# A change to a kernel

A Trainium2 kernel in raw Bass. Each change is traced through the code before it is run; then its result is given, and at the end why.

## The inputs

From the reference program:

~~~python
D_MODEL = 1024
BATCH = 1
SEQ = 1024
DEPTH = 1
MLA_HEADS = 8
MLA_NOPE = 64
MLA_ROPE = 32
MLA_V = 64
MLA_QK = MLA_NOPE + MLA_ROPE
MLA_Q_RANK = 256
MLA_KV_RANK = 128
RET_HEADS = 4
RET_DK = 64
RET_DV = 128
CHUNK = 128
Q_BLOCK = 128
D_FF = 4 * D_MODEL
ROPE_BASE = 10000.0
EPS = 1e-5
MLA_WIDTH = MLA_HEADS * MLA_V
RET_WIDTH = RET_HEADS * RET_DV
MIX_WIDTH = MLA_WIDTH + RET_WIDTH
ALPHA = (2.0 * DEPTH) ** 0.25
BETA = (8.0 * DEPTH) ** -0.25
IN_SPLITS = (MLA_Q_RANK, MLA_KV_RANK, MLA_ROPE,
             RET_HEADS * RET_DK, RET_HEADS * RET_DK, RET_WIDTH, RET_WIDTH)
IN_WIDTH = sum(IN_SPLITS)
IN_OFFSETS = tuple(int(v) for v in np.cumsum(IN_SPLITS)[:-1])
CHUNK_2 = 64
MEM_LEN = 256
EPS_2 = 1e-6
DA_HEADS = 4
DA_QK_DIM = D_MODEL // 16
DA_V_DIM = 2 * DA_QK_DIM
DA_QK_COLS = DA_HEADS * 2 * DA_QK_DIM
DA_WIDTH = DA_HEADS * DA_V_DIM
GLA_HEADS = 4
GLA_K_DIM = D_MODEL // 16
GLA_V_DIM = D_MODEL // 8
GLA_QK_COLS = GLA_HEADS * GLA_K_DIM
GLA_GATE_RANK = 16
def setup_inputs(seed=0):
    out = dict(first_inputs(seed))
    for name, value in second_inputs(seed + 1).items():
        if name != "x":
            out[name + "_2"] = value
    return out
def setup_inputs(seed=0):
    import zlib
    import numpy as np
    out = dict(_drawn_inputs(seed))
    spreads = {}
    factors = {'mla_q_norm': 8.0,
     'w_uq': 3.151,
     'mla_kv_norm': 5.114,
     'ret_gn_g': 4.909,
     'ret_gn_b': 5.673,
     'da_q_norm_2': 3.379,
     'da_k_norm_2': 3.148,
     'da_out_norm_2': 3.391,
     'gla_out_norm_2': 3.862,
     'norm_cross_2': 5.33,
     'norm_mem_2': 7.755,
     'cross_q_norm_2': 6.221,
     'cross_k_norm_2': 8.0,
     'b_group_2': 47.416,
     'b_expert_2': 33.08,
     'norm_ffn_2': 8.0}
    for name, (base, spread) in spreads.items():
        noise = np.random.default_rng([zlib.crc32(name.encode()), seed]).standard_normal(out[name].shape)
        drawn = base * np.exp(spread * noise) if base else spread * noise
        out[name] = __import__('jax').numpy.asarray(drawn.astype(out[name].dtype))
    for name, factor in factors.items():
        out[name] = (out[name] * factor).astype(out[name].dtype)
    return out
~~~

## The kernel

This version passes the check below. Parts that the changes do not touch are left out, as marked.

~~~python
import itertools
import math
from contextlib import ExitStack
import numpy as np
import concourse.bass as bass
from concourse import mybir
F32 = mybir.dt.float32
F32R = mybir.dt.float32r
I32 = mybir.dt.int32
U32 = mybir.dt.uint32
BF16 = mybir.dt.bfloat16
ALU = mybir.AluOpType
# ... lines 13 to 23 left out
def const_table():
# ... lines 25 to 31 left out
    parts = {
        "ident": np.eye(128),
        "one": np.ones((128, 128)),
# ... lines 35 to 54 left out
class Sig:
# ... lines 56 to 59 left out
    def up(self):
        self.n += self.by
        return self.h
# ... lines 63 to 67 left out
    def close(self):
        assert all(h is not self.h for h, _ in self.pool)
        self.pool.append((self.h, self.n))
# ... lines 71 to 77 left out
    def wait_ge(self, h, v):
        if v > self.seen.get(id(h), 0):
            self.eng.wait_ge(h, v)
            self.seen[id(h)] = v
def program(nc, X, out, cst, scr):
    ctx = ExitStack()
    with ctx:
# ... lines 85 to 91 left out
        ST = ctx.enter_context(nc.sbuf_tensor("ST", [128, 1280], F32))
        PS = ctx.enter_context(nc.psum_tensor("PS", [128, 8, 512], F32))
        pe, dve, act, gps, sp = nc.tensor, nc.vector, nc.scalar, nc.gpsimd, nc.sync
        P, V, A, G, S = Waits(pe), Waits(dve), Waits(act), Waits(gps), Waits(sp)
        p_pool, v_pool, a_pool, g_pool, d_pool, f_pool = (Pool(new_sem) for _ in range(6))
        def by_pe(name):
            return Sig(p_pool, name)
        def by_dve(name):
            return Sig(v_pool, name)
        def by_act(name):
            return Sig(a_pool, name)
# ... lines 103 to 106 left out
        def close(*sigs):
            for s_ in sigs:
                s_.close()
        def fetched(name):
            return Sig(f_pool, name, 16)
        vs, as_, gs = by_dve("dve_step"), by_act("act_step"), by_pool("pool_step")
        area = [ExitStack(), None]
        ctx.callback(lambda: area[0].close())
        def layout(*parts, rows=None, tail=()):
            area[0].close()
# ... lines 117 to 122 left out
        def slot(i, n=1):
            if i < 2:
                return XR[:, i * SL:(i + n) * SL]
            return area[1][:, (i - 2) * SL:(i - 2 + n) * SL]
        def C(name):
            a, n = CONSTS[name]
            return CT[:, a:a + n]
        def mm(o, pairs, start=True, stop=True):
            for n, (l, r) in enumerate(pairs):
                ins = pe.matmul(o, l, r, start=(start and n == 0), stop=(stop and n == len(pairs) - 1), skip_group_check=True)
            return ins
# ... lines 134 to 138 left out
        def tr(o, i):
            k = i.shape[0]
            return pe.transpose(o, i, C("ident")[0:k, 0:k])
# ... lines 142 to 163 left out
        bank = [(vs.h, 0)] * 8
# ... lines 165 to 167 left out
        cols_pe, posr_ok, cols_ok = by_pe("cols_pe"), by_dve("posr_ok"), by_dve("cols_ok")
        lam_ok, cs_ok, ang_ok, sin_ok = by_dve("lam_ok"), by_dve("cs_ok"), by_dve("ang_ok"), by_act("sin_ok")
        c_in, cst2_in = landed("c_in"), landed("cst2_in")
        CST1 = sum(CONSTS[n_][1] for n_ in ("ident", "one", "inv"))
        nl_ok, nl_mm, nlam_ok = by_dve("nl_ok"), by_pe("nl_mm"), by_dve("nlam_ok")
        w_ada, b_ada = X["w_ada"][0], X["b_ada"][0]
        ADA_SLOT = [(slot(5 + n).rearrange("p (k n) -> p k n", k=8),
                     w_ada[:, 512 * n:512 * n + 512].rearrange("(p k) n -> p k n", p=128)) for n in range(4)]
        ada_in = [landed(f"ada_in{n}") for n in range(4)]
# ... lines 177 to 204 left out
        ce, cs = st("ce", 8), st("cs", 8)
# ... lines 206 to 216 left out
        le_ok, ce_ok = by_act("le_ok"), by_act("ce_ok")
        def sp_x(a, b):
            for t in range(a, b):
                sp.dma_start(XRES[:, t, :], x_in[:, t, :]).then_inc(x_t[t].up(), 16)
        def sp_setup():
            sp.dma_start(cc, X["c"][0].rearrange("(p k) -> p k", p=128)).then_inc(c_in.up(), 16)
            sp_x(0, 2)
# ... lines 224 to 233 stand in the diff
            act.activation(ce, cc, ACT.Exp, scale=-1.0).then_inc(ce_ok.up(), 1)
        def act_lambda():
            A.wait_ge(*lam_ok[1])
            act.activation(le, ls, ACT.Exp).then_inc(le_ok.up(), 1)
        def act_angles():
            A.wait_ge(*ang_ok[1])
            act.activation(SIN[:, :, :], RA, ACT.Sin).then_inc(sin_ok.up(), 1)
# ... lines 241 to 255 left out
        def pe_setup():
            P.wait_ge(*cst_in[1])
            P.wait_ge(*cols_in[len(VECS) + 5])
            tr(PS[:, 7, 0:75], ROWS[0:75, :])
            tr(PS[:, 7, 256:272], BROWS[0:16, :])
            P.wait_ge(*posr_ok[1])
            tr(PS[:, 7, 128:136], POSR).then_inc(cols_pe.up(), 1)
        epsc = st("epsc", 2)
        eps_ok = by_dve("eps_ok")
        def dve_condition():
            dve.memset(epsc[:, 0:1], EPS).then_inc(eps_ok.up(), 1)
            dve.memset(epsc[:, 1:2], EPS2).then_inc(eps_ok.up(), 1)
            V.wait_ge(*ce_ok[1])
# ... lines 269 to 272 left out
            dve.tensor_tensor(cs, ce, cc, ALU.mult).then_inc(cs_ok.up(), 1)
        def dve_setup():
# ... lines 275 to 277 left out
            dve.tensor_reduce(ls, lamp, AX, ALU.add).then_inc(lam_ok.up(), 1)
            V.wait_ge(*pos_in[1])
            dve.tensor_copy(POSR, POSI).then_inc(posr_ok.up(), 1)
        def dve_cols():
            V.wait_ge(*cols_pe[1])
            dve.tensor_copy(COLS, PS[:, 7, 0:75]).then_inc(vs.up(), 1)
            dve.tensor_copy(BCOLS, PS[:, 7, 256:272]).then_inc(vs.up(), 1)
            dve.tensor_copy(posf, PS[:, 7, 128:136]).then_inc(cols_ok.up(), 1)
        def dve_lambda():
            V.wait_ge(*le_ok[1])
            dve.tensor_scalar(nl1, le[:, 1:2], le[:, 0:1], -0.2, ALU.subtract, ALU.add).then_inc(nl_ok.up(), 1)
        def pe_lambda():
            P.wait_ge(*nl_ok[1])
            P.wait_ge(*cols_ok[1])
            mm(PS[:, 7, 0:1], [(C("one")[0:1, :], nl1)]).then_inc(nl_mm.up(), 1)
# ... lines 293 to 295 left out
        def dve_angles():
            V.wait_ge(*cst_in[1])
            V.wait_ge(*cols_ok[1])
            for t in range(8):
                dve.tensor_scalar(RA[:, t, :], C("inv"), posf[:, t:t + 1], None, ALU.mult).then_inc(vs.up(), 1)
# ... lines 301 to 309 left out
            dve.tensor_scalar(RA, RA, PI, -PI, ALU.min, ALU.max).then_inc(ang_ok.up(), 1)
            V.wait_ge(*ang_ok.last)
            dve.scalar_tensor_tensor(out=RK, in0=RA, scalar=-1.0, in1=RA, op0=ALU.mult,
                                     op1=ALU.max).then_inc(vs.up(), 1)
            V.wait_ge(*vs.last)
            dve.tensor_scalar(RK, RK, -1.0, math.pi / 2, ALU.mult, ALU.add).then_inc(ang_ok.up(), 1)
        sp_setup()
        act_setup()
# ... lines 318 to 327 stand in the diff
        mv = st("mv", 16).rearrange("p (t n) -> p t n", t=8)
        rst = st("rst", 8)
        lng_in, lnb_in, x0_ok = fetched("lng_in"), fetched("lnb_in"), by_pool("x0_ok")
        ab = {tag: [st(a + tag, 8) for a in ("A", "B", "osc")] for tag in ("1", "2")}
        A1, B1, _ = ab["1"]
        A2, B2, _ = ab["2"]
        def act_ln_std(t, var, std):
# ... lines 335 to 345 stand in the diff
                A.wait_ge(*fm_pe[n + 1])
                act.copy(XT[:, c, 512 * th:512 * th + 512], PS[:, n % 4, :]).then_inc(fm_ev.up(), 1)
# ... lines 348 to 361 stand in the diff
            for c in range(5, 8):
                act.activation(XT[:, c, :], XT[:, c, :], ACT.Identity, scale=A1[:, c:c + 1],
                               bias=B1[:, c:c + 1]).then_inc(fm_a.up(), 1)
            act_lambda()
# ... lines 366 to 379 stand in the diff
            P.wait_ge(*ln_done[4 * th + 4])
            if n >= 4:
                P.wait_ge(*fm_ev[n - 3])
            for u in range(4):
                ins = tr(PS[:, n % 4, 128 * u:128 * u + 128], XRES[:, 4 * th + u, 128 * c:128 * c + 128])
            ins.then_inc(fm_pe.up(), 1)
        def pe_mod():
            pe_mod_chunk(0)
# ... lines 388 to 406 stand in the diff
            else:
                V.wait_ge(*last)
                dve.scalar_tensor_tensor(out=o, in0=w, scalar=cs[:, k:k + 1], in1=o, op0=ALU.mult,
                                         op1=ALU.add).then_inc(done.up(), 1)
        def dve_ln_stats(t, var):
            V.wait_ge(*vs.last)
            for h in range(2):
                dve.bn_stats(bst[:, h, :], XRES[:, t, 512 * h:512 * h + 512]).then_inc(vs.up(), 1)
# ... lines 415 to 424 left out
        def dve_mod_cols(tag, g, b, sh, sc, ok):
            a1, b1, one_sc = ab[tag]
            V.wait_ge(*mod_ok.last)
# ... lines 428 to 430 left out
            dve.tensor_tensor(b1, b, one_sc, ALU.mult).then_inc(vs.up(), 1)
            V.wait_ge(*vs.last)
            dve.tensor_tensor(b1, b1, sh, ALU.add).then_inc(ok.up(), 1)
        def dve_mod():
            dve_condition()
            for t in range(8):
                V.wait_ge(*x_t[t][1])
                dve_ln(t, ln_var, ln_std, ln_done)
# ... lines 439 to 449 stand in the diff
            V.wait_ge(*fm_ev[16])
            for c in range(5):
                dve.tensor_scalar(XT[:, c, :], XT[:, c, :], A1[:, c:c + 1], B1[:, c:c + 1], ALU.mult,
                                  ALU.add).then_inc(fm_v.up(), 1)
            dve_lambda()
            dve_angles()
        def pool_mod():
            G.wait_ge(*mod_ok[1])
            gps.dma_start(bc(2), X["ln_in_g"].partition_broadcast(128)).then_inc(lng_in.up(), 16)
            gps.dma_start(bc(3), X["ln_in_b"].partition_broadcast(128)).then_inc(lnb_in.up(), 16)
        pe_mod()
        act_mod()
# ... lines 462 to 469 stand in the diff
        lr = st("lr", 16).rearrange("p (t n) -> p t n", t=8)
        TMP = slot(9)[:, 0:2048]
        KR = st("kr", 256).rearrange("p (t n) -> p t n", t=8)
        T1 = TMP[:, 256:384].rearrange("p (t n) -> p t n", t=8)
        T2 = TMP[:, 384:512].rearrange("p (t n) -> p t n", t=8)
        LW = kmajor(4, w_in[:, 0:416])
        lat_in, lat_mm, lat_sq = landed("lat_in"), by_pe("lat_mm"), by_act("lat_sq")
        lat_cp, lat_ms, lat_std, latn_ok, kr_ok = (by_dve("lat_cp"), by_dve("lat_ms"), by_act("lat_std"),
# ... lines 478 to 548 left out
        gt_in, modr_in = landed("gt_in"), landed("modr_in")
        aq_w, aq_mm, ar_ok = by_dve("aq_w"), by_pe("aq_mm"), by_dve("ar_ok")
# ... lines 551 to 564 left out
        def dve_ada_unit(u):
            if u >= 2:
                V.wait_ge(*aq_mm[u - 1])
            for k in range(8):
                V.wait_ge(*aq_in[k // 4][u + 1])
                dve_weighted(AS[u % 2], AQ[k // 4][:, k % 4, :], k, aq_w, aq_w.last)
        def pe_ada_unit(u):
# ... lines 572 to 577 left out
            mm(PS[64:65, ROW_BANK[t], 256 * h:256 * h + 256], [(C("one")[:, 0:1], AS[u % 2])]).then_inc(aq_mm.up(), 1)
# ... lines 579 to 582 left out
                V.wait_ge(*ab_in[t % 2][t // 2 + 1])
                dve.tensor_tensor(AROW[t % 2], PS[64:65, ROW_BANK[t], :], AROW[t % 2], ALU.add).then_inc(ar_ok.up(), 1)
        def pool_ada_row(t):
            G.wait_ge(*ar_ok[t + 1])
            gps.dma_start(mod_rows[:, 512 * t:512 * t + 512], AROW[t % 2]).then_inc(ar_out[t % 2].up(), 16)
        WQK, WV, WG = (kmajor(s, w_in[:, a:a + 512]) for s, a in ((7, 416), (8, 928), (6, 1440)))
        rqk_in, rv_in, rg_in = landed("rqk_in"), landed("rv_in"), landed("rg_in")
        def sp_ret():
# ... lines 591 to 597 stand in the diff
        sp_ret()
        sp_ada()
        pe_lat()
        act_lat()
        dve_lat()
        for t in range(3):
            pool_ada_row(t)
        bank[0], bank[1], bank[2], bank[3] = lat_cp[5], lat_cp[6], lat_cp[7], lat_cp[8]
        bank[5], bank[7] = ar_ok[2], nlam_ok[1]
        close(ln_var, ln_std, ab1_ok, lat_sq, lat_ms, lat_std)
# ... lines 608 to 621 left out
        r_qk, r_v, r_g, r_tq, r_tk, r_s, r_c, r_kv, r_in = (
            by_pe(n) for n in ("r_qk", "r_v", "r_g", "r_tq", "r_tk", "r_s", "r_c", "r_kv", "r_in"))
        rq_cp, rv_cp, rq_ev, rk_ev, r_eg, rs_std = (
            by_act(n) for n in ("rq_cp", "rv_cp", "rq_ev", "rk_ev", "r_eg", "rs_std"))
        r_rot, r_kz, r_sc, r_sta, r_xi, r_add, r_silu, sta0_ok, rs_var, rs_ok = (
            by_dve(n) for n in ("r_rot", "r_kz", "r_sc", "r_sta", "r_xi", "r_add", "r_silu", "sta0_ok", "rs_var", "rs_ok"))
        def sp_ada_rows():
# ... lines 629 to 632 left out
            sp.dma_start(GT1, mod_rows[0, 0:1024].partition_broadcast(128)).then_inc(gt_in.up(), 16)
            sp.dma_start(GT2, mod_rows[0, 3072:4096].partition_broadcast(128)).then_inc(gt_in.up(), 16)
            sp.dma_start(MODR, mod_rows[0, 1024:3072].rearrange("(k p) -> k p", p=128)).then_inc(modr_in.up(), 16)
# ... lines 636 to 647 left out
        def pe_ret():
            P.wait_ge(*cst2_in[1])
            for t in range(8):
# ... lines 651 to 664 left out
                for h in range(4):
                    ins = tr(PS[0:64, 3, 128 * h:128 * h + 128], RQK[:, 64 * h:64 * h + 64])
                ins.then_inc(r_tq.up(), 1)
                P.wait_ge(*(rk_ev[t] if t else bank[4]))
                for h in range(4):
                    ins = tr(PS[0:64, 4, 128 * h:128 * h + 128], RQK[:, 256 + 64 * h:320 + 64 * h])
# ... lines 671 to 698 left out
        def act_ret():
            A.wait_ge(*cst2_in[1])
            A.wait_ge(*kr_ok[1])
            for t in range(8):
                A.wait_ge(*r_qk[t + 1])
                A.wait_ge(*r_rot[t])
                act.copy(QK, PS[:, 0, :]).then_inc(rq_cp.up(), 1)
# ... lines 706 to 708 left out
                act.copy(VT, PS[:, 1, :]).then_inc(rv_cp.up(), 1)
                A.wait_ge(*r_tq[t + 1])
                A.wait_ge(*r_c[t])
                act.copy(QKT[:, 0:512], PS[0:64, 3, :]).then_inc(rq_ev.up(), 1)
                A.wait_ge(*r_tk[t + 1])
                act.copy(QKT[:, 512:1024], PS[0:64, 4, :]).then_inc(rk_ev.up(), 1)
# ... lines 715 to 723 left out
        def dve_ret():
# ... lines 725 to 730 left out
            for t in range(8):
# ... lines 732 to 738 left out
                dve.tensor_tensor(h4(KZ), h4(RQK[:, 256:512]), b4(C("zet"), 64), ALU.mult).then_inc(r_kz.up(), 1)
# ... lines 740 to 743 left out
                dve.tensor_tensor(SC, PS[:, 5, :], C("dec"), ALU.mult).then_inc(r_sc.up(), 1)
# ... lines 745 to 747 left out
                dve.tensor_tensor(s4, s4, b4(C("gc")[0:64, :], 128, 64), ALU.mult).then_inc(vs.up(), 1)
# ... lines 749 to 752 left out
                dve.tensor_tensor(o3, h4(PS[:, 6, :]), b4(C("xi"), 128), ALU.mult).then_inc(r_xi.up(), 1)
# ... lines 754 to 780 left out
        bank[0], bank[1], bank[2], bank[3] = rq_cp[8], rv_cp[8], r_silu[8], r_sta[8]
        bank[4], bank[5], bank[6], bank[7] = rk_ev[8], r_sc[8], r_xi[8], r_add[8]
        close(lat_mm, fm_pe, r_g, r_tq, r_tk, r_s, r_c, r_kv, rq_cp, rv_cp, rq_ev, rk_ev, r_eg)
        close(r_rot, r_kz, r_sc, r_xi, sta0_ok)
# ... lines 785 to 799 left out
        lt_pe, lt_ev = by_pe("lt_pe"), by_act("lt_ev")
        ro_n, ro_ok = by_act("ro_n"), by_pool("ro_ok")
# ... lines 802 to 809 left out
        def pe_lat_turn():
            P.wait_ge(*latn_ok[8])
            for n, (c, th) in enumerate(LT):
                P.wait_ge(*(lt_ev[n - 1] if n >= 2 else bank[n]))
                for u in range(4):
                    ins = tr(PS[:, n % 2, 128 * u:128 * u + 128], LAT[:, 4 * th + u, 128 * c:128 * c + 128])
# ... lines 816 to 850 left out
        bank[0], bank[1] = lt_ev[5], lt_ev[6]
        close(r_qk)
# ... lines 853 to 855 left out
        for g in range(2):
            m_q, m_k, m_tq, m_tk = (by_pe(n) for n in ("m_q", "m_k", "m_tq", "m_tk"))
            m_va, m_qt = by_act("m_va"), by_act("m_qt")
            m_rot, m_kt = by_dve("m_rot"), by_dve("m_kt")
            def pe_turn_heads(t):
# ... lines 861 to 864 left out
                for h in range(4):
                    ins = tr(PS[0:96, 2, 128 * h:128 * h + 128], QTM[:, h, :])
                ins.then_inc(m_tq.up(), 1)
                P.wait_ge(*(m_kt[t] if t else bank[3]))
                for h in range(4):
                    ins = tr(PS[0:96, 3, 128 * h:128 * h + 128], KTM[:, h, :])
# ... lines 871 to 887 left out
            def act_turn_heads(t):
                A.wait_ge(*m_tq[t + 1])
                act.copy(QT[0:96, :, 128 * t:128 * t + 128], h4(PS[0:96, 2, :])).then_inc(m_qt.up(), 1)
            def act_heads():
# ... lines 892 to 895 left out
                for t in range(8):
# ... lines 897 to 902 left out
                    act.copy(QTM[:, :, 0:64], h4(PS[:, b0, 0:384])[:, :, 0:64]).then_inc(as_.up(), 1)
                    A.wait_ge(*m_k[t + 1])
                    act.copy(KTM[:, :, 0:64], k3[:, :, 0:64]).then_inc(as_.up(), 1)
                    act.copy(KTM[:, :, 64:96], KR[:, t, :].unsqueeze(1).to_broadcast([128, 4, 32])).then_inc(as_.up(), 1)
                    act.copy(h4(VA[:, t, :]), k3[:, :, 64:128]).then_inc(m_va.up(), 1)
# ... lines 908 to 912 left out
                if g == 0:
                    A.wait_ge(*cs_ok[1])
# ... lines 915 to 942 left out
            close(m_q, m_k, m_tq, m_tk)
            bank[2], bank[3] = m_qt.last, m_kt.last
            s_pe, t0_pe, t1_pe, o_pe = (by_pe(n) for n in ("s_pe", "t0_pe", "t1_pe", "o_pe"))
            p_ok, pt0_ok = by_act("p_ok"), by_act("pt0_ok")
# ... lines 947 to 952 left out
            def pe_att():
                P.wait_ge(*m_qt[8])
                P.wait_ge(*m_kt[8])
                for n in range(NI + 2):
# ... lines 957 to 966 left out
                    if 1 <= n <= NI:
# ... lines 968 to 971 left out
                        for j in range(min(i + 1, 4)):
                            ins = tr(PS[:, 4, 128 * j:128 * j + 128], PB[k % 2][:, 128 * j:128 * j + 128])
                        ins.then_inc(t0_pe.up(), 1)
                        if i >= 4:
                            P.wait_ge(*(pt1_ok[long_before(k)] if long_before(k) else m_va[8]))
                            for j in range(4, i + 1):
                                ins = tr(PS[:, 5, 128 * j - 512:128 * j - 384], PB[k % 2][:, 128 * j:128 * j + 128])
# ... lines 979 to 989 left out
            def act_att():
                A.wait_ge(*m_tk[8])
                for n in range(NI + 1):
# ... lines 993 to 1003 left out
                    if n >= 1:
# ... lines 1005 to 1010 left out
                        act.copy(PTB[k % 2][:, 0:w_], PS[:, 4, 0:w_]).then_inc(pt0_ok.up(), 1)
            def dve_att():
                for n in range(NI + 2):
                    if n < NI:
# ... lines 1015 to 1020 left out
                        dve.tensor_tensor(d, d, C("caus"), ALU.add).then_inc(vs.up(), 1)
# ... lines 1022 to 1051 left out
            close(m_rot, m_kt, m_va, m_qt, s_pe, t0_pe, t1_pe, bias_ok, pt1_ok, pt0_ok, p_ok)
            if g == 0:
                close(o_ev)
        close(rs_nb, rs_std, rs_var, lt_pe, lt_ev, ro_n, rs_ok, latn_ok, kr_ok, r_sta, r_silu, r_add)
        close(*x_t, cst_in, cst2_in, nl_ok, nl_mm, cols_in, pos_in, lam_in, c_in, *ada_in, *aq_in, *ab_in, *ar_out, aq_w, aq_mm, ar_ok)
# ... lines 1057 to 1063 left out
        def project(tag, x_mm, wd, src, scale_of, areas, first_load, pe_ready, act_ready, dve_ready, dve_evac, evac_done,
# ... lines 1065 to 1067 left out
            x_tr = by_pe(tag + "_tr")
            x_hi, x_ok = by_act(tag + "_hi"), by_dve(tag + "_ok")
            if begun is None:
                w_hi, w_ok = by_act(tag + "_whi"), by_dve(tag + "_wok")
# ... lines 1072 to 1092 left out
            def pe_turn(m):
# ... lines 1094 to 1096 left out
                for u in range(4):
                    ins = tr(PS[:, m % 4, 128 * u:128 * u + 128], src(4 * th + u, c))
# ... lines 1099 to 1117 left out
            def act_cut(i):
# ... lines 1119 to 1121 left out
                act.copy(half(wh, i), half(wr, i)).then_inc(w_hi.up(), 1)
# ... lines 1123 to 1175 left out
            close(x_tr, x_hi, x_ok, w_hi, w_ok, *w_in_)
        MIX = [slot(4).rearrange("p (t n) -> p t n", t=8), slot(5).rearrange("p (t n) -> p t n", t=8)]
        one1 = C("one")[:, 0:1]
# ... lines 1179 to 1182 left out
        wo_ev, ln1_var, ln1_done, ln1_std = by_dve("wo_ev"), by_dve("ln1_var"), by_dve("ln1_done"), by_act("ln1_std")
        mod2_tr, mod2_ok, ab2_ok = by_pe("mod2_tr"), by_dve("mod2_ok"), by_dve("ab2_ok")
        def pe_late_mod():
            P.wait_ge(*modr_in[1])
            P.wait_ge(*bank[3])
            tr(PS[:, 3, 0:16], MODR).then_inc(mod2_tr.up(), 1)
        def dve_late_mod():
            V.wait_ge(*mod2_tr[1])
            dve.tensor_copy(MODT[:, 16:32], PS[:, 3, 0:16]).then_inc(mod_ok.up(), 1)
            dve_mod_cols("2", cols["l1g"], cols["l1b"], MODT[:, 16:24], MODT[:, 24:32], ab2_ok)
            V.wait_ge(*gt_in[2])
# ... lines 1194 to 1219 left out
        QB = [CSN[:, 0:512], C("dec")]
# ... lines 1221 to 1231 left out
        f_tr, f1_mm, f2_mm, u_tr = by_pe("f_tr"), by_pe("f1_mm"), by_pe("f2_mm"), by_pe("u_tr")
        f_q, f_hi, f1_relu, f1_hi, fc_hi = (by_act(n) for n in ("f_q", "f_hi", "f1_relu", "f1_hi", "fc_hi"))
# ... lines 1234 to 1237 left out
        ln2_var, ln2_done, ln2_std = by_dve("ln2_var"), by_act("ln2_done"), by_act("ln2_std")
        x1_mul, ln2_nb, x2_v, um_r = by_dve("x1_mul"), by_dve("ln2_nb"), by_dve("x2_v"), by_dve("um_r")
        nb8 = st("nb8", 8)
        um_sq, um_std, u_ok, xt3_a = by_act("um_sq"), by_act("um_std"), by_act("u_ok"), by_act("xt3_a")
# ... lines 1242 to 1256 left out
        def pe_ff_turn(th, cs):
            for c in cs:
# ... lines 1259 to 1261 left out
                for u in range(4):
                    ins = tr(PS[:, 4 * th + c % 4, 128 * u:128 * u + 128], XRES[:, 4 * th + u, 128 * c:128 * c + 128])
                ins.then_inc(f_tr.up(), 1)
        def act_ff_turn(th, cs):
            A.wait_ge(*ab2_ok[1])
            A.wait_ge(*wo_mm[24 if th == 0 else 32])
            for c in cs:
# ... lines 1269 to 1275 left out
        def dve_ff_turn(th, cs):
            for c in cs:
# ... lines 1278 to 1282 left out
        def act_cut(i):
            A.wait_ge(*fw_in[i % 2][i // 2 + 1])
            A.wait_ge(*(chunk_used(i - 2) if i >= 2 else wo_mm[(30, 32)[i]]))
            act.copy(chunk(FWH, i), chunk(FWR, i)).then_inc(fc_hi.up(), 1)
# ... lines 1287 to 1318 left out
        def pe_u_turn(th):
            P.wait_ge(*u_ok[4 * th + 4])
            for c in range(8):
                P.wait_ge(*(u_done(8 * th + c - 3) if 8 * th + c >= 4 else f1_sq[61 + c]))
                for u_ in range(4):
                    ins = tr(PS[:, c % 4, 128 * u_:128 * u_ + 128], U[:, 4 * th + u_, 128 * c:128 * c + 128])
# ... lines 1325 to 1330 left out
        def act_ff():
            for g in range(8):
# ... lines 1333 to 1335 left out
                for m, (cc, fb, th) in enumerate(F1):
# ... lines 1337 to 1348 left out
                    act.copy(HHH[:, 2 * cc + fb, 512 * th:512 * th + 512], QB[q % 2]).then_inc(f1_hi.up(), 1)
# ... lines 1350 to 1472 left out
        wo_mm = by_pe("wo_mm")
# ... lines 1474 to 1492 left out
        bank[3] = mod_ok[2]
# ... lines 1494 to 1497 left out
        close(o_pe, o_ev, ro_ok, r_in, ln1_var, ln1_std)
        close(lat_in, rqk_in, rv_in, rg_in, lng_in, lnb_in)
        sp_ff()
        pool_ff_gains()
        pe_ff()
        act_ff()
        dve_ff()
        pool_ff()
# ... lines 1506 to 1512 stand in the diff
        WQK2, WV2, WG2 = (kmajor(s, wi2[:, a:a + 512]) for s, a in ((8, 1536), (7, 2048), (6, 2560)))
        x_rows = scr[0].rearrange("(t p) d -> p t d", p=128)
        WGR = st("wgr", 128).rearrange("p (k n) -> p k n", k=8)
        GW = bc(1)[0:17, 512:768]
        GQ = slot(9)[:, 0:2048].rearrange("p (h n) -> p h n", h=2)
        GK = slot(10)[:, 0:2048].rearrange("p (h n) -> p h n", h=2)
        GR = bc(0)[0:17, :]
        gqk_in, gv_in, gg_in, x_out = (landed(n) for n in ("gqk_in", "gv_in", "gg_in", "x_out"))
        wgr_in, gw_in = fetched("wgr_in"), fetched("gw_in")
        g_qk, g_gr = by_pe("g_qk"), by_pe("g_gr")
        gq_a, gq_v, gr_one, gr_ok = by_act("gq_a"), by_dve("gq_v"), by_dve("gr_one"), by_dve("gr_ok")
# ... lines 1524 to 1538 left out
        g_z, g_l, g_v, g_kt, g_pp, g_pf, g_u0, g_u1, g_g, g_o = (
            by_pe("gla_" + n) for n in ("z", "l", "v", "kt", "pp", "pf", "u0", "u1", "g", "o"))
        a_ln, a_ee, a_ep, a_en, a_el, a_vg, a_ke, a_sq, a_eg = (
            by_act("gla_" + n) for n in ("ln", "ee", "ep", "en", "el", "vg", "ke", "sq", "eg"))
# ... lines 1543 to 1632 left out
        bank[0], bank[1], bank[2], bank[3] = xt3_a[11], xt3_v[3], xt3_a[12], xt3_v[4]
        bank[4], bank[5], bank[6], bank[7] = gq_done(4), gq_done(5), gr_ok[2], gq_done(7)
# ... lines 1635 to 1641 left out
        MPI, MFI = (C(n).bitcast(I32).unsqueeze(1).unsqueeze(1).to_broadcast([128, 2, 2, 128]) for n in ("mp", "mf"))
# ... lines 1643 to 1667 left out
        dw_hi, dw_lo, dx_hi, dx_lo = by_act("dw_hi"), by_dve("dw_lo"), by_act("dx_hi"), by_dve("dx_lo")
        d_mm = by_pe("d_mm")
# ... lines 1670 to 1680 left out
        def act_dcut(i):
# ... lines 1682 to 1688 left out
            act.copy(dhalf(DWH, i), dhalf(DWR, i)).then_inc(dw_hi.up(), 1)
# ... lines 1690 to 1700 left out
        def act_dx(a, b):
            for k in range(a, b):
                act.copy(DX3H[dx_at(k)], XT[dx_at(k)]).then_inc(dx_hi.up(), 1)
# ... lines 1704 to 1708 left out
        def pe_gla():
            for t in range(8):
                xt = [XT[:, k, 128 * t:128 * t + 128] for k in range(8)]
                P.wait_ge(*v_la[t + 1])
                for k3, freed in enumerate((a_el, v_s1, v_s0)):
                    P.wait_ge(*(freed[t] if t else bank[3 + k3]))
                    for hp in range(2):
                        ins = mm(PS[:, 3 + k3, 128 * hp:128 * hp + 128],
                                 [(LA[:, 128 * hp:128 * hp + 128], C("tri")[:, 128 * k3:128 * k3 + 128])])
# ... lines 1718 to 1722 left out
                for hp in range(2):
                    ins = tr(PS[:, 2, 128 * hp:128 * hp + 128], K4[:, 128 * hp:128 * hp + 128])
# ... lines 1725 to 1760 left out
        def act_gla():
            A.wait_ge(*gz_ok[2])
            for t in range(8):
# ... lines 1764 to 1773 left out
                act.copy(VG, PS[:, 0, :]).then_inc(a_vg.up(), 1)
                A.wait_ge(*g_kt[t + 1])
                act.copy(KE, PS[:, 2, 0:256]).then_inc(a_ke.up(), 1)
# ... lines 1777 to 1858 left out
        bank[0], bank[2], bank[3] = a_vg[8], a_ke[8], a_el[8]
        bank[4], bank[5] = v_s1[8], a_ee[8]
        close(f1_mm, f2_mm, u_tr, fc_lo, g_qk, g_gr, gq_a, gq_v, gr_one, gr_ok, xt3_a, xt3_v, u_ok, x2_p, x2_v)
        close(g_z, g_l, g_kt, g_pp, g_pf, g_u0, g_u1, a_ln, a_ep, a_en)
        close(v_la, v_k4, v_k3, v_k2, v_past, v_fut, v_at0, v_eld, gz_ok)
# ... lines 1864 to 1870 left out
        d_tr, dsq_ok, dstd_ok, dqk_ok, dv_ok, gstd_ok = (
            by_pe("d_tr"), by_act("dsq_ok"), by_act("dstd_ok"), by_act("dqk_ok"), by_act("dv_ok"), by_act("gstd_ok"))
# ... lines 1873 to 1884 left out
        mem_sq, mem_std, mem_ok = by_act("mem_sq"), by_act("mem_std"), by_dve("mem_ok")
        mt_tr, mt_ok, mt_copy = by_pe("mt_tr"), by_act("mt_ok"), by_pool("mt_copy")
# ... lines 1887 to 1905 left out
        def pe_mem_turn(p):
            P.wait_ge(*mem_ok[2])
            P.wait_ge(*(mt_ok[2 * p - 2] if p >= 2 else v_go[8]))
            for c in (2 * p, 2 * p + 1):
                for t in range(2):
                    ins = tr(PS[:, 6 + p % 2, 256 * (c % 2) + 128 * t:256 * (c % 2) + 128 * t + 128],
# ... lines 1912 to 1934 left out
        def pe_da_turn(q):
            P.wait_ge(*dn_ok[q + 1])
            P.wait_ge(*(dqk_ok[q] if q else bank[4]))
            for h in range(4):
                ins = tr(PS[:, 4, 128 * h:128 * h + 128], DQT[q % 4][:, 128 * h:128 * h + 128])
# ... lines 1940 to 1968 left out
        dmask_ok = by_act("dmask_ok")
        def act_da_mask():
            act.copy(EYE_R, C("ident")).then_inc(dmask_ok.up(), 1)
            act.copy(CHM_R, C("chm")).then_inc(dmask_ok.up(), 1)
        def act_da():
# ... lines 1974 to 1976 left out
            for q in range(24):
# ... lines 1978 to 1986 left out
                if n == 2:
                    act.copy(DV[:, t, :], PS[:, DB[t % 4], :]).then_inc(dv_ok.up(), 1)
# ... lines 1989 to 2040 left out
        bank[0], bank[2], bank[3], bank[5] = dv_ok[5], dv_ok[6], dv_ok[7], dv_ok[8]
        bank[1], bank[6], bank[7] = v_sg[8], mt_ok[6], mt_ok[8]
        bank[4] = dqk_ok[16]
# ... lines 2044 to 2054 left out
        da_s, da_t0, da_t1, da_o = (by_pe(n) for n in ("da_s", "da_t0", "da_t1", "da_o"))
        da_e, da_pt0, da_sq, dos_std, da_ev = (by_act(n) for n in ("da_e", "da_pt0", "da_sq", "dos_std", "da_ev"))
# ... lines 2057 to 2070 left out
        wo2_w, wo2_whi, wo2_wok = [landed(f"wo2_w{i}") for i in range(2)], by_act("wo2_whi"), by_dve("wo2_wok")
# ... lines 2072 to 2075 left out
        def act_first_cut():
            A.wait_ge(*wo2_w[0][1])
            act.copy(QWH[:, 0:2048], QWR[:, 0:2048]).then_inc(wo2_whi.up(), 1)
# ... lines 2079 to 2082 left out
        ck_mm, ck_ev, ck_sq, ck_std = by_pe("ck_mm"), by_act("ck_ev"), by_act("ck_sq"), by_act("ck_std")
# ... lines 2084 to 2104 left out
        def act_ckv(n):
            if n in CK_LAST:
# ... lines 2107 to 2110 left out
                if k < 4:
                    act.copy(CK4[:, :, 2 * n_:2 * n_ + 2, 128 * t:128 * t + 128],
                             ps.rearrange("p (h d n) -> p d h n", h=2, d=2)).then_inc(ck_ev.up(), 1)
                else:
                    if k == 4:
                        A.wait_ge(*mt_copy[1])
                    act.copy(CV[:, t, 512 * (n_ - 2):512 * (n_ - 2) + 512], ps).then_inc(ck_ev.up(), 1)
# ... lines 2118 to 2150 left out
        def pe_da_att():
# ... lines 2152 to 2154 left out
            for n in range(NI + 2):
# ... lines 2156 to 2167 left out
                if 1 <= n <= NI:
# ... lines 2169 to 2172 left out
                    for j in range(min(i + 1, 4)):
                        ins = tr(PS[:, 4, 128 * j:128 * j + 128], PC[k % 2][:, 128 * j:128 * j + 128])
                    ins.then_inc(da_t0.up(), 1)
                    if i >= 4:
                        P.wait_ge(*(da_pt1[long_before(k)] if long_before(k) else ck_ev[4]))
                        for j in range(4, i + 1):
                            ins = tr(PS[:, 5, 128 * j - 512:128 * j - 384], PC[k % 2][:, 128 * j:128 * j + 128])
# ... lines 2180 to 2193 left out
        def act_da_att():
            A.wait_ge(*d_mm[48])
            for n in range(NI + 3):
# ... lines 2197 to 2205 left out
                if 1 <= n <= NI:
# ... lines 2207 to 2211 left out
                    act.copy(PT2[k % 2][:, 0:w_], PS[:, 4, 0:w_]).then_inc(da_pt0.up(), 1)
# ... lines 2213 to 2291 left out
        bank[0] = bank[1] = bank[2] = bank[3] = da_e[2 * NI]
        bank[4], bank[5], bank[6], bank[7] = da_pt0[NI], da_pt1.last, da_ev[NI], ck_ev[8]
        close(d_tr, dsq_ok, dstd_ok, dqk_ok, dv_ok, gstd_ok, dms_ok, dn_ok, gms_ok, grs_ok)
        close(g_v, g_g, g_o, a_el, a_vg, a_ke, v_q1, v_at, v_s1, v_s0, v_sg, v_go, dw_hi, dx_hi, dw_lo, dx_lo)
        close(a_ee, a_eg, a_sq, v_ss)
        close(dmask_ok, daq8_ok, da_r, da_s, da_t0, da_t1, da_sq, da_b, da_c)
        MIX2 = [DO, GO]
        wo2_ev, uc_sq, uc_ms, uc_std, uc_ok = (by_dve("wo2_ev"), by_act("uc_sq"), by_dve("uc_ms"), by_act("uc_std"),
# ... lines 2300 to 2349 left out
        ck_tr, ux_tr = by_pe("ck_tr"), by_pe("ux_tr")
        ck_ok, ux_hi, cw_hi = (by_act(n) for n in ("ck_ok", "ux_hi", "cw_hi"))
        ux_lo, cw_lo = by_dve("ux_lo"), by_dve("cw_lo")
        cq_mm, cq_ok = by_pe("cq_mm"), by_dve("cq_ok")
# ... lines 2354 to 2360 left out
        def act_cw(i):
            A.wait_ge(*cq_in[i // 2][1])
            A.wait_ge(*wo2_mm[32])
            act.copy(cw_part(CWH3, i), cw_part([CQW[0][0], CQW[1][0]], i)).then_inc(cw_hi.up(), 1)
# ... lines 2365 to 2368 left out
        def pe_ck_turn(p):
            t, dc = divmod(p, 2)
            P.wait_ge(*ck_n[2 * t + dc + 1])
            for h in range(4):
                ins = tr(PS[:, p, 128 * h:128 * h + 128], CK4[:, dc, h, 128 * t:128 * t + 128])
# ... lines 2374 to 2379 left out
        def pe_ux(m):
# ... lines 2381 to 2386 left out
            for u_ in range(4):
                ins = tr(PS[:, m % (4, 2)[th], 128 * u_:128 * u_ + 128], U[:, 4 * th + u_, 128 * c:128 * c + 128])
# ... lines 2389 to 2400 left out
        wo2_mm = by_pe("wo2_mm")
# ... lines 2402 to 2406 left out
        close(da_o, da_e, da_pt0, da_pt1, da_ev, don_ok, gon_ok, dag_ok, mem_sq, mem_std, d_mm, dos_std, dos_ok)
        close(uc_sq, uc_ms, uc_std)
        close(gqk_in, gv_in, gg_in, x_out, wgr_in, gw_in, *dw_in, mem_in)
# ... lines 2410 to 2422 left out
        cq_tr, cs_mm, cp_tr, co_mm = (by_pe(n) for n in ("cq_tr", "cs_mm", "cp_tr", "co_mm"))
        cq_sq, cq_std, cqt_ok, cp_ok = (by_act(n) for n in ("cq_sq", "cq_std", "cqt_ok", "cp_ok"))
# ... lines 2425 to 2446 left out
        def pe_cross():
# ... lines 2448 to 2453 left out
            for t in range(8):
                if t:
                    pe_values(t - 1)
                for dc in range(2):
# ... lines 2458 to 2460 left out
                    for h in range(4):
                        ins = tr(PS[:, 2 + dc, 128 * h:128 * h + 128], CQ[:, 256 * h + 128 * dc:256 * h + 128 * dc + 128])
# ... lines 2463 to 2480 left out
                for m in range(2):
                    P.wait_ge(*cp_ok[4 * t + 4])
                    P.wait_ge(*co_ok[t])
                    for h in range(4):
                        ins = tr(PS[:, 6 + m, 128 * h:128 * h + 128], CP[:, h, 128 * m:128 * m + 128])
# ... lines 2486 to 2561 left out
        bank[0] = bank[1] = cq_ok[8]
        bank[2], bank[3], bank[4], bank[5] = cqt_ok[15], cqt_ok[16], cp_ok[32], cp_ok[32]
        bank[6] = bank[7] = co_ok[8]
        close(wo2_mm, wo2_ev, mt_tr, mt_ok, ck_mm, ck_tr, ck_sq, ck_std, ck_ok, ck_ev, mem_ok, uc_ok, mt_copy, ck_rs, ck_n)
        close(ux_hi, ux_lo, cw_hi, cw_lo, ux_tr, cq_std, cq_ms)
# ... lines 2567 to 2574 left out
        ue_sq, ue_ms, ue_std, ue_n, ue_ok = by_act("ue_sq"), by_dve("ue_ms"), by_act("ue_std"), by_dve("ue_n"), by_dve("ue_ok")
        rt_tr, rt_ok, lg_mm = by_pe("rt_tr"), by_act("rt_ok"), by_pe("lg_mm")
# ... lines 2577 to 2596 left out
        def turn_tile(t):
            P.wait_ge(*ue_ok[t + 1])
            for hf in range(2):
                P.wait_ge(*rt_ok[2 * (t - 1) + hf + 1 if t else 0])
                for c in range(4):
                    ins = tr(PS[:, hf, 128 * c:128 * c + 128], U[:, t, 512 * hf + 128 * c:512 * hf + 128 * c + 128])
# ... lines 2603 to 2618 left out
        def act_turn_tile(t):
            for hf in range(2):
                A.wait_ge(*rt_tr[2 * t + hf + 1])
                act.copy(RT[:, 4 * hf:4 * hf + 4, :], PS[:, hf, :].rearrange("p (c n) -> p c n", c=4)).then_inc(rt_ok.up(), 1)
# ... lines 2623 to 2638 left out
        co2_mm = by_pe("co2_mm")
# ... lines 2640 to 2651 left out
        close(cq_mm, cq_tr, cs_mm, cp_tr, co_mm, cq_sq, cqt_ok, cp_ok, cq_ok, cb_ok, cr_ok, cpt_ok, co_ok)
        close(*ckv_in, *cq_in)
# ... lines 2654 to 2669 left out
        class Experts:
            def __init__(self, tag, columns, apart):
# ... lines 2672 to 2682 left out
                self.x_tr, self.used, self.h_tr = by_pe(tag + "x_tr"), by_pe(tag + "used"), by_pe(tag + "h_tr")
                self.w_hi, self.x_hi, self.silu, self.h_hi = (by_act(tag + n_) for n_ in ("w_hi", "x_hi", "silu", "h_hi"))
# ... lines 2685 to 2712 left out
        def act_wcut(e, i):
            if i < len(e.order):
                A.wait_ge(*e.w_in[i % NR][i // NR + 1])
                A.wait_ge(*e.used[max(i - NH + 1, 0)])
                act.copy(cut_at(MH, i), raw(i)).then_inc(e.w_hi.up(), 1)
# ... lines 2718 to 2740 left out
        def pe_rows(e, j):
            for hf in range(2):
                P.wait_ge(*e.x_in[j % 2][j // 2 + 1])
                P.wait_ge(*e.x_lo[2 * max(j - 1, 0) + hf + 1 if j else 0])
                for c in range(4):
                    ins = tr(PS[:, hf, 128 * c:128 * c + 128], XB[j % 2][:, 512 * hf + c:512 * hf + 512:4])
                ins.then_inc(e.x_tr.up(), 1)
        def act_rows(e, j):
            for hf in range(2):
# ... lines 2750 to 2752 left out
                act.copy(MXH[j % 2][:, 4 * hf:4 * hf + 4, :], h4(PS[:, hf, :])).then_inc(e.x_hi.up(), 1)
# ... lines 2754 to 2782 left out
        def pe_hid(e, j):
            P.wait_ge(*e.h_ok[j + 1])
            P.wait_ge(*e.h_lo[j])
            for c in range(4):
                a = 256 * (c // 2) + c % 2
                ins = tr(PS[:, 4, 128 * c:128 * c + 128], HID[:, a:256 * (c // 2) + 256:2])
# ... lines 2789 to 2805 left out
        def act_experts(e):
            act_rows(e, 0)
            for j in range(e.n + 1):
# ... lines 2809 to 2823 left out
                if j < e.n:
# ... lines 2825 to 2827 left out
                    act.copy(MTH, PS[:, 4, :]).then_inc(e.h_hi.up(), 1)
# ... lines 2829 to 2919 left out
        io = C("io")
        thr = C("thr")
        BX = [128, 16, 32]
        ge_in, ge_ok, dd_in, dd_ok = by_dve("ge_in"), by_act("ge_ok"), by_dve("dd_in"), by_act("dd_ok")
        mem_of, mem_mm, ph_ok, idx_mm, idx_ok = (
            by_dve("mem_of"), by_pe("mem_mm"), by_dve("ph_ok"), by_pe("idx_mm"), by_dve("idx_ok"))
        gt_ok, gr_of, gs_mm, gs_ok = by_dve("gt_ok"), by_pool("gr_of"), by_pe("gs_mm"), by_dve("gs_ok")
        ob_ok, blk_ok, eq2_ok = by_dve("ob_ok"), by_pool("blk_ok"), by_dve("eq2_ok")
        ov_in, ov_mm, ov_ok = by_pool("ov_in"), by_pe("ov_mm"), by_dve("ov_ok")
# ... lines 2929 to 3003 left out
        def dve_route():
            V.wait_ge(*co2_mm[32])
            dve.tensor_copy(SUB, C("su")).then_inc(vs.up(), 1)
            dve.tensor_copy(ONEB, C("one")).then_inc(vs.up(), 1)
            dve.tensor_scalar(T16, C("tok"), C("tok")[:, 0:1], 1.0 / 128, ALU.subtract, ALU.mult).then_inc(vs.up(), 1)
# ... lines 3009 to 3013 left out
            dve.tensor_scalar(RBV[:, :, 0:32], OH, C("tok")[:, 0:1], None, ALU.mult).then_inc(vs.up(), 1)
# ... lines 3015 to 3109 left out
        def pool_over_rows():
            G.wait_ge(*eq2_ok[1])
            gps.tensor_scalar(RB2[:, :, 0:NOVF], EQ2, C("tok")[:, 0:1], None, ALU.mult).then_inc(ov_in.up(), 1)
# ... lines 3113 to 3181 left out
        P, V, A, G, S = outside
# ... lines 3183 to 3201 left out
~~~

## The check

Each version is built for the chip and then run in the instruction-level simulator with its race detector on. The run must end, and the outputs must be finite and agree with the reference within bounds. A version can fail by a data race, a semaphore race, a deadlock, NaN or inf, wrong values, a read of memory that it has not written, or a refusal by the build. The simulator fills memory that was never written with NaN and refuses most reads of bytes that still belong to an earlier tile.

## Change 1, to the kernel above

~~~diff
--- before.py
+++ after.py
@@ -224,10 +224,10 @@
             sp.dma_start(*ADA_SLOT[0]).then_inc(ada_in[0].up(), 16)
             sp_x(2, 4)
             sp.dma_start(CT[:, 0:CST1], cst[:, 0:CST1]).then_inc(cst_in.up(), 16)
+            sp_x(4, 6)
             sp.dma_start(*ADA_SLOT[1]).then_inc(ada_in[1].up(), 16)
-            sp_x(4, 6)
+            sp_x(6, 8)
             sp.dma_start(*ADA_SLOT[2]).then_inc(ada_in[2].up(), 16)
-            sp_x(6, 8)
             sp.dma_start(*ADA_SLOT[3]).then_inc(ada_in[3].up(), 16)
         def act_setup():
             A.wait_ge(*c_in[1])
@@ -318,10 +318,7 @@
         pool_setup()
         MODT = st("modt", 32)
         GT1, GT2 = bc(0), bc(1)
-        MROW = slot(10)[0:1, 0:1024].rearrange("p (b n) -> p b n", b=2)
-        MACC = slot(9)[:, 0:512]
-        mod_mm, mod_tr, mod_row, mod_ok = by_pe("mod_mm"), by_pe("mod_tr"), by_act("mod_row"), by_dve("mod_ok")
-        mod_acc = by_dve("mod_acc")
+        mod_mm, mod_ok = by_pe("mod_mm"), by_dve("mod_ok")
         ln_var, ln_done, ln_std = by_dve("ln_var"), by_dve("ln_done"), by_act("ln_std")
         ab1_ok, fm_pe, fm_ev, fm_a, fm_v = by_dve("ab1_ok"), by_pe("fm_pe"), by_act("fm_ev"), by_act("fm_a"), by_dve("fm_v")
         bst = st("bst", 12).rearrange("p (a n) -> p a n", a=2)
@@ -335,11 +332,6 @@
             A.wait_ge(*eps_ok[2])
             A.wait_ge(*var[t + 1])
             act.activation(rst[:, t:t + 1], mv[:, t, 1:2], ACT.Sqrt, bias=epsc[:, 0:1]).then_inc(std.up(), 1)
-        def act_mod_row(n):
-            A.wait_ge(*mod_mm[n + 1])
-            if n >= 2:
-                A.wait_ge(*mod_tr[n - 1])
-            act.copy(MROW[:, n % 2, :], PS[0:1, 4 + n % 2, :]).then_inc(mod_row.up(), 1)
         def act_x_evict(th):
             for c in range(8):
                 n = 8 * th + c
@@ -348,14 +340,11 @@
         def act_mod():
             for t in range(4):
                 act_ln_std(t, ln_var, ln_std)
-            act_mod_row(0)
             act_x_evict(0)
             act_ln_std(4, ln_var, ln_std)
             act_ln_std(5, ln_var, ln_std)
-            act_mod_row(1)
             act_ln_std(6, ln_var, ln_std)
             act_ln_std(7, ln_var, ln_std)
-            act_mod_row(2)
             act_x_evict(1)
             A.wait_ge(*ab1_ok[1])
             A.wait_ge(*fm_ev[16])
@@ -366,14 +355,10 @@
         def pe_mod_chunk(n):
             P.wait_ge(*cs_ok[1])
             P.wait_ge(*ada_in[n][1])
-            if n >= 2:
-                P.wait_ge(*mod_row[n - 1])
-            mm(PS[0:1, 4 + n % 2, :], [(cs[:, k:k + 1], ADA_SLOT[n][0][:, k, :]) for k in range(8)]).then_inc(mod_mm.up(), 1)
-        def pe_mod_turn(n):
-            P.wait_ge(*mod_row[n + 1])
             for u in range(4):
-                ins = tr(PS[:, 6, 4 * n + u:4 * n + u + 1], MROW[:, n % 2, 128 * u:128 * u + 128])
-            ins.then_inc(mod_tr.up(), 1)
+                ins = mm(PS[:, 6, 4 * n + u:4 * n + u + 1],
+                         [(ADA_SLOT[n][0][:, k, 128 * u:128 * u + 128], cs[:, k:k + 1]) for k in range(8)])
+            ins.then_inc(mod_mm.up(), 1)
         def pe_x_turn(n):
             th, c = divmod(n, 8)
             P.wait_ge(*cst_in[1])
@@ -388,19 +373,13 @@
             for n in range(8):
                 pe_x_turn(n)
             pe_mod_chunk(1)
-            pe_mod_turn(0)
             pe_setup()
             pe_mod_chunk(2)
-            pe_mod_turn(1)
             for n in range(8, 12):
                 pe_x_turn(n)
-            pe_mod_turn(2)
+            pe_mod_chunk(3)
             for n in range(12, 16):
                 pe_x_turn(n)
-            P.wait_ge(*mod_acc[8])
-            for u in range(4):
-                ins = mm(PS[:, 6, 12 + u:13 + u], [(MACC[:, 128 * u:128 * u + 128], C("one")[:, 0:1])])
-            ins.then_inc(mod_tr.up(), 1)
         def dve_weighted(o, w, k, done, last):
             if k == 0:
                 dve.tensor_scalar(o, w, cs[:, k:k + 1], None, ALU.mult).then_inc(done.up(), 1)
@@ -439,11 +418,7 @@
                 if t == 3:
                     dve_setup()
             dve_cols()
-            V.wait_ge(*ada_in[3][1])
-            V.wait_ge(*cs_ok[1])
-            for k in range(8):
-                dve_weighted(MACC, ADA_SLOT[3][0][:, k, :], k, mod_acc, mod_acc.last)
-            V.wait_ge(*mod_tr[4])
+            V.wait_ge(*mod_mm[4])
             dve.tensor_tensor(MODT[:, 0:16], PS[:, 6, 0:16], BCOLS, ALU.add).then_inc(mod_ok.up(), 1)
             dve_mod_cols("1", cols["lng"], cols["lnb"], MODT[:, 0:8], MODT[:, 8:16], ab1_ok)
             V.wait_ge(*ab1_ok.last)
@@ -462,8 +437,8 @@
         dve_mod()
         pool_mod()
         bank[0], bank[1], bank[2], bank[3] = fm_ev[13], fm_ev[14], fm_ev[15], fm_ev[16]
-        bank[4], bank[5], bank[6], bank[7] = mod_row[3], mod_row[2], mod_ok[1], cols_ok[1]
-        close(cols_pe, posr_ok, lam_ok, le_ok, ce_ok, mod_acc)
+        bank[6], bank[7] = mod_ok[1], cols_ok[1]
+        close(cols_pe, posr_ok, lam_ok, le_ok, ce_ok)
         w_in = X["w_in"][0]
         LAT = slot(10)[:, 0:8 * 416].rearrange("p (t n) -> p t n", t=8)
         lss = st("lss", 16).rearrange("p (t n) -> p t n", t=8)
@@ -591,7 +566,7 @@
             sp.dma_start(CT[:, CST1:], cst[:, CST1:]).then_inc(cst2_in.up(), 16)
             S.wait_ge(*mod_mm[3])
             sp.dma_start(*WQK).then_inc(rqk_in.up(), 16)
-            S.wait_ge(*mod_acc[8])
+            S.wait_ge(*mod_mm[4])
             sp.dma_start(*WV).then_inc(rv_in.up(), 16)
             sp.dma_start(*WG).then_inc(rg_in.up(), 16)
         sp_lat()
@@ -1506,7 +1481,7 @@
         bank[4], bank[5], bank[6], bank[7] = f2_ev[125], f2_ev[126], f2_ev[127], f2_ev[128]
         close(wo_mm, wo_ev, f_tr, f_hi, f_q, f_lo, f1_relu, f1_sq, f1_hi, f1_lo, fc_hi, ab2_ok, ln1_done, x2_mul, ln2_nb, um_r)
         close(x1_mul, ln2_var, ln2_done, ln2_std, um_sq, um_std, x1_ok, x0_ok)
-        close(mod_mm, mod_tr, mod_row, mod_ok, mod2_tr, fm_ev, gt_in, modr_in)
+        close(mod_mm, mod_ok, mod2_tr, fm_ev, gt_in, modr_in)
         close(*fw_in, l1g_in, l1b_in, l2g_in, l2b_in)
         close(wu_in, wk_in, gng_in, gnb_in)
         wi2 = X["w_in_2"][0]
~~~

### Trace

**Step 1. Hunks, in order.**
- 1a, `sp_setup`: `sp_x(4, 6)` and `sp_x(6, 8)` each move ahead of one `ADA_SLOT` load. Touches XRES tiles 4 to 7, `x_t`, slots 6 and 7, `ada_in[1]`, `ada_in[2]`.
- 1b, declarations: `MROW` (slot 10), `MACC` (slot 9), `mod_tr`, `mod_row`, `mod_acc` go; `mod_mm` and `mod_ok` stay.
- 1c, `act_mod_row` and its three calls go: ACT no longer reads PSUM banks 4 and 5.
- 1d, `pe_mod_chunk`: weights become stationary, `cs` moving, output `PS[:, 6, 4n+u]`; `pe_mod_turn` goes.
- 1e, `pe_mod`: turns removed, `pe_mod_chunk(3)` added, the `mod_acc` wait and the `MACC` matmuls removed.
- 1f, `dve_mod`: the eight weighted ops and the waits on `ada_in[3]` and `cs_ok` go; the wait becomes `mod_mm[4]`.
- 1g, `bank[4]` and `bank[5]` are no longer assigned; the close lists shrink.
- 1h, `sp_ret`: `mod_acc[8]` becomes `mod_mm[4]` before `WV` and `WG`.

**Step 2. DMA order (1a).** Could a moved load close a wait cycle or hit busy bytes? None of the moved issues carries a wait, the destinations (XRES tiles, slots 5 to 8) are distinct, and each tile has its own semaphore `x_t[t]`. Consumers wait by name: `V.wait_ge(*x_t[t][1])` and `P.wait_ge(*ada_in[n][1])`. Only arrival times change.

**Step 3. Arithmetic of the new chunk (1d).** The slot view is `(k n) -> p k n`, k=8, filled from `"(p k) n -> p k n"`; `cc` is loaded by `"(p k) -> p k"`, and `cs` is made elementwise from it. So row 8p+k of `w_ada` meets `cs[p,k]`. The matmul computes lhsT.T @ rhs: lhsT is `ADA_SLOT[n][0][:, k, 128u:128u+128]`, [128,128]; rhs is `cs[:, k:k+1]`, [128,1]; the output [128,1] at partition m is the sum over p of W[p,k,128u+m]·cs[p,k], accumulated over the eight k.
- n=0, u=0: column 0 holds outputs 0 to 127.
- n=2, u=1: column 9 holds outputs 1024+128+m = 1152+m = 128·9+m.
- n=3, u=3: column 15 holds outputs 1920 to 2047.

The removed path turned `MROW[..., 128u:128u+128]` into that same column 4n+u, and n=3 went to 12+u. `BCOLS` has sixteen columns on that layout. The values agree.

**Step 4. Accumulation flags.** Does `start=True` of group u+1 spoil group u in the same bank? `mm` gives start only at pair 0 and stop at pair 7. The Trainium skill's PSUM page says a first matmul clears the written bits across the bank on the quadrants, not the data. Group u has issued all eight matmuls before group u+1 begins, and matmuls complete in order, so no group is open when the bits go. At n=0: 32 matmuls, columns 0 to 3; the start at column 1 leaves column 0's data standing. Between chunks the printed turns write banks 0 to 3, and `pe_setup` writes bank 7. At the end columns 0 to 15 are all written, which is exactly what DVE reads. No partial sum is lost.

**Step 5. Operand legality.** Stationary is 128 wide, moving is one column, and output is one fp32 column of one bank. The removed final matmul already paired a stationary from the same `area` (`MACC`, slot 9) with a one-column moving operand; `cs` and the ada slots already met in one matmul with roles swapped. Both are in SBUF on 128 partitions starting at 0. Legal.

**Step 6. Signal count.** `ins` after the u loop is the eighth matmul of u=3, with one increment per chunk. Four chunks take `mod_mm` to 4 above its base. Since the TensorE page states matmuls complete in program order, `mod_mm[n+1]` covers all 32 matmuls of chunk n. DVE's `mod_mm[4]` thus covers the bank; after that wait the PE has no bank-6 write until code gated through `bank[6] = mod_ok[1]`. Does PE collide with DVE on bank 6? DVE reads it only after the fourth increment, and turns 12 to 15 use banks 0 to 3. Different banks, so no conflict.

**Step 7. Deadlock.** PE order: chunk 0, turns 0–7, chunk 1, `pe_setup`, chunk 2, turns 8–11, chunk 3, turns 12–15.
- Chunk 0 needs `cs_ok` from `dve_condition`, which needs `ce_ok` from `act_setup`: both are first in their queues.
- Turns 0–7 need `ln_done[4]` and `fm_ev`; ACT evicts after four std ops, with no module wait between.
- `pe_setup` needs `posr_ok`, given by `dve_setup` at t=3.
- Turn 8 needs `ln_done[8]`: DVE reaches it with ACT std 4 to 7, which follow `act_x_evict(0)`.
- Turn 11 needs `fm_ev[8]`, the last eviction of half 0; chunk 3 then needs only DMA.
- DVE after `dve_cols` waits `mod_mm[4]`; nothing PE needs before chunk 3 comes from DVE after that point.
- Turns 12 to 15 need `fm_ev[9..12]`, from ACT, which waits for `ab1_ok` only after all sixteen evictions.

No cycle.

**Step 8. Waits lost with removed blocks.** DVE dropped `V.wait_ge(*cs_ok[1])`, yet `dve_ada_unit` later reads `cs` as a scalar on DVE, and the VectorE page warns that same-engine read-after-write needs a semaphore. Is it still ordered? DVE waits `mod_mm[4]`; PE issued that only after `P.wait_ge(*cs_ok[1])`. The chain is cs write, `cs_ok`, PE, `mod_mm`, DVE, so the read is covered.

PE lost `mod_acc[8]`, which implied DVE had read bank 7. The next printed PE write there, `pe_lambda`, has `P.wait_ge(*cols_ok[1])` of its own. ACT lost `mod_mm`, but waits `ab1_ok[1]`, behind `mod_ok` and `mod_mm[4]`.

**Step 9. Slot reuse (1h).** `WQK` goes to slot 7 = `ADA_SLOT[2]` after `mod_mm[3]`; `WV` to slot 8 = `ADA_SLOT[3]` after `mod_mm[4]`; `WG` to slot 6 = `ADA_SLOT[1]`, chunk 1, also covered. The only readers of slot 8 are now the chunk 3 matmuls. `mod_acc[8]` had also told SP that DVE was through `dve_cols`; that function reads only PSUM. LayerNorm and `dve_setup` are still implied, through `ln_done[8]` at turn 8 and `posr_ok` in `pe_setup`. Slots 9 and 10 simply lose `MACC` and `MROW`.

**Step 10. Banks 4 and 5.** Unassigned, they keep `(vs.h, 0)`. `wait_ge` skips when `v > seen` is false, so a wait for 0 emits nothing. Nothing printed touches banks 4 or 5 before the ada rows or `pe_ret`, so there is nothing to wait for; `bank[5]` is set to `ar_ok[2]` afterwards. The lines that set `ROW_BANK` are left out.

**Step 11. Names and pools.** The close lists no longer hold `mod_acc`, `mod_tr` or `mod_row`, and no printed line still uses them. Recycled semaphores carry their count (`self.pool.append((self.h, self.n))`) and stay within one engine's pool, so values keep rising.

**Step 12. Weighing.** No fault is found in the printed lines. The riskiest new access is DVE's read of `PS[:, 6, 0:16]`, closed by `V.wait_ge(*mod_mm[4])`; next is the `WV` load over slot 8, closed by `S.wait_ge(*mod_mm[4])`. The residue of doubt is in the omitted ada lines. The forecast is a pass.

Verdict before the run: it passes the check (chance of passing: 91 in 100).

### Result

The version failed with a data race.

~~~text
RaceCondition: Single-core race (core 0)
READ(ST) without proper synchronization with prior op WRITE(ST) which is DVE instruction #50, but this READ is only synchronized with DVE instructions through #48.
Prior Instruction I-458 : DVE TensorCopy out=[dt.float32@ST_set+75:[[1280, 128], [1, 16]]] in=[dt.float32@PS_set+3840:[[4096, 128], [1, 16]]]  update:S[dve_step]++1
Current Instruction I-461 : DVE TensorTensor wait:S[mod_mm]>=4 out=[dt.float32@ST_set+131:[[1280, 128], [1, 16]]] in=[dt.float32@PS_set+3072:[[4096, 128], [1, 16]], dt.float32@ST_set+75:[[1280, 128], [1, 16]]] op=AluOpType.add  update:S[mod_ok]++1
  F
~~~

## Trying a fix

The message puts the write at DVE instruction #50, `dve.tensor_copy(BCOLS, PS[:, 7, 256:272])`, sixteen columns at ST+75, raising `dve_step`. The read is I-461, the `MODT` add, which takes `BCOLS` as its second input and waits only for `mod_mm` >= 4. That wait is synchronized with DVE only through #48, before `dve_cols`: chunk 3 on PE waits for no signal of `dve_cols`. Removing the `dve_weighted` loop set this off, because its waits on `mod_acc.last` followed later DVE operations and so also covered the copy. A repair needs a DVE completion wait at or after #50, or an explicit drain, before the add. `vs.last` at that point is exactly that copy's signal. The later `COLS` reads in `dve_mod_cols` stand behind `mod_ok.last`, and the `posf` readers wait for `cols_ok`, so no other printed place needs mending.

~~~diff
--- before.py
+++ after.py
@@ -419,4 +419,5 @@
                     dve_setup()
             dve_cols()
+            V.wait_ge(*vs.last)
             V.wait_ge(*mod_mm[4])
             dve.tensor_tensor(MODT[:, 0:16], PS[:, 6, 0:16], BCOLS, ALU.add).then_inc(mod_ok.up(), 1)
~~~

`vs.last` names the increment on the `BCOLS` copy, so the add can no longer read ahead of it; `mod_mm[4]` still covers the PSUM input. The wait needs only an earlier DVE operation, whose own input comes from `pe_setup`, so it adds no cycle, semaphore or space. What remains is a second fault hidden by the first, chiefly in the left-out ada and latent lines that once relied on the removed signals. Chance of passing: 88 in 100.

The patched version passed the check.

The run confirms that waiting for the `BCOLS` copy removes the race and that no second fault shows in the check; the patched version was not run on a chip. It is a cure and adds no more order than needed: the wait names the copy itself, and the `posf` copy is already issued before it. Only the overlap between the end of `BCOLS` and the `MODT` add goes. The move to PE stays whole.

## Why change 1 failed

The VectorE page warns that the DRAIN after each op does not make a same-engine read-after-write safe, and the check wants a VectorE read of what an earlier VectorE instruction wrote covered by a wait or an explicit drain. Before the change, the `dve_weighted` chain supplied it, and PE's wait for `mod_acc[8]` stood before `mod_tr[4]`.

Harm on a chip is unsettled: the page measured such reads stale, but also that one intervening DVE op removes the staleness, and the `posf` copy intervenes here.

The trace in hindsight. Step 8 went wrong. Under "Waits lost with removed blocks" it tested only `cs` for the read-after-write hazard it cited, and passed over `BCOLS`, the SBUF input of the instruction behind the new wait. It also treated the removed DVE block as if only its `cs_ok` wait mattered. Item 1f of step 1 had already left the waits on `mod_acc.last` inside `dve_weighted` out of its list.

Step 6 closed `mod_mm[4]` for `PS[:, 6, 0:16]` alone. Step 12 repeated that and found no fault in the printed lines, although both the copy and the add are printed. Step 7 held the clue: none of the signals it lists as needed by PE up to chunk 3 is raised in `dve_cols`, so `mod_mm[4]` cannot prove `dve_cols` finished.

The passing run of the patched version bears out the arithmetic, flags and deadlock steps (3, 4 and 7) as far as the check reaches.

To carry over. When a change removes a chain of same-engine operations, list the operands of the instructions that follow it on that engine. On VectorE, for each operand that an earlier instruction of the same engine wrote, check that a remaining wait, either directly or traced through the other engines' own waits, or an explicit drain covers that write.
